# A change to a kernel

A Trainium2 kernel in raw Bass. Each change is traced through the code before it is run; then its result is given, and at the end why.

## The inputs

From the reference program:

~~~python
D_MODEL = 1024
BATCH = 1
SEQ = 256
DEPTH = 2
N_MEM = 256
HEAD_DIM = 64
MIX_WIDTH = D_MODEL
MEM_HEADS = 4
MEM_WIDTH = MEM_HEADS * HEAD_DIM
MAIN_WIDTH = MIX_WIDTH - MEM_WIDTH
SB_HEADS = MAIN_WIDTH // HEAD_DIM
CONV_WIDTH = 3
D_FF = -(-8 * D_MODEL // (3 * 256)) * 256
N_A_LAYERS = DEPTH // 2
N_B_LAYERS = DEPTH - N_A_LAYERS
BLOCK_Q = 128
EPS = 1e-6
CHUNK = 64
N_META = 16
Q_BLOCK = 128
N_MIXERS = 3
NEG_INF = -1e30
REL_BUCKETS = 32
REL_MAX_DIST = 128
REL_HEADS = 16
D_FF_2 = 2816
A_HEADS = 8
A_HD = 64
A_VD = 2 * A_HD
B_HEADS = 16
B_Q_RANK = 256
B_KV_RANK = 256
B_VD = 64
IDX_HEADS = 8
IDX_DIM = 64
TOPK_MAX = 256
C_Q_HEADS = 16
C_KV_HEADS = 2
C_GROUP = C_Q_HEADS // C_KV_HEADS
C_HD = 64
WINDOW = 128
WINDOW_CHUNKS = -(-WINDOW // CHUNK)
C_BEHIND = WINDOW_CHUNKS * CHUNK
_drawn_inputs = setup_inputs
def setup_inputs(seed=0):
    out = dict(first_inputs(seed))
    for name, value in second_inputs(seed + 1).items():
        if name != "x":
            out[name + "_2"] = value
    return out
def setup_inputs(seed=0):
    import zlib
    import numpy as np
    out = dict(_drawn_inputs(seed))
    spreads = {}
    factors = {'kv_norm': 2.742, 'mem_norm': 5.979, 'b_q_norm_2': 8.0}
    for name, (base, spread) in spreads.items():
        noise = np.random.default_rng([zlib.crc32(name.encode()), seed]).standard_normal(out[name].shape)
        drawn = base * np.exp(spread * noise) if base else spread * noise
        out[name] = __import__('jax').numpy.asarray(drawn.astype(out[name].dtype))
    for name, factor in factors.items():
        out[name] = (out[name] * factor).astype(out[name].dtype)
    return out
~~~

## The kernel

This version passes the check below. Parts that the changes do not touch are left out, as marked.

~~~python
from contextlib import ExitStack
import numpy as np
import concourse.bass as bass
from concourse import mybir
F32 = mybir.dt.float32
F32R = mybir.dt.float32r
ACT = mybir.ActivationFunctionType
ALU = mybir.AluOpType
AX = mybir.AxisListType
P = 128
D = 1024
KT = D // P
SEQ = 256
META = 16
TOK = META + SEQ
REAL = slice(META, TOK)
ALL = slice(0, TOK)
F = 2816
# ... lines 19 to 22 left out
MEM = 256
# ... lines 24 to 28 left out
SLOT = 3 * KT * P
# ... lines 30 to 32 left out
COL_A, COL_B, COL_M = slice(0, KEYS_A), slice(KEYS_A, KEYS_A + TOK), slice(KEYS_A + TOK, KEYS_A + TOK + META)
LOG = KEYS_A + TOK + META
LOGB = KEYS_A + TOK
KEY_TILES = (slice(0, META), QA, QB)
# ... lines 37 to 47 left out
        self.name, self.count, self.dmas, self.size, self.first = name, count, dmas, size, None
class Chunks:
    def __init__(self, stages):
        self.stages, self.at, self.landed = stages, [], []
        total = [0, 0]
        for st in stages:
# ... lines 54 to 60 stand in the diff
    triple = KT * P * 3
    names = [("mem0", 2, 3, triple), ("conv", MT, 3, triple), ("wo0", 4, 2, 2 * KT * P),
             ("up0", FT, 2, 2 * KT * P), ("down0", KT, 1, F),
             ("mem1", 2, 3, triple), ("stick", MT, 3, triple), ("wo1", 4, 2, 2 * KT * P),
# ... lines 65 to 73 left out
def two_blocks(nc, A, out):
    st, chunks = plan()
    ctx = ExitStack()
    def sb(name, shape, dt=F32, where=ctx):
        return where.enter_context(nc.sbuf_tensor(name, shape, dt))
    def sem(name):
        return ctx.enter_context(nc.semaphore(name))
    with ctx:
# ... lines 82 to 84 left out
        raw = [sb(f"raw{s}", [P, SLOT]) for s in range(2)]
        w_hi = [sb(f"w_hi{s}", [P, SLOT], F32R) for s in range(2)]
        w_lo = [sb(f"w_lo{s}", [P, SLOT], F32R) for s in range(2)]
        rstd, lnv, ssq, sq = sb("rstd", [P, TOK]), sb("lnv", [P, TOK]), sb("ssq", [P, TOK]), sb("sq", [P, 2, TOK])
        ident, ones, halves, tri = (sb(n, [P, P]) for n in ("ident", "ones", "halves", "tri"))
        eps, gains, small = sb("eps", [P, 1]), sb("gains", [P, P + KT]), sb("small", [P, 4])
# ... lines 91 to 93 left out
        with ExitStack() as one:
# ... lines 95 to 100 left out
            with ExitStack() as ph:
                xin, memin = sb("xin", [P, 2, D], F32, ph), sb("memin", [P, 2, D], F32, ph)
                metain = sb("metain", [META, D], F32, ph)
                vecs, vecs2 = sb("vecs", [P, P], F32, ph), sb("vecs2", [4, P], F32, ph)
            with ExitStack() as ph:
                qkv = sb("qkv", [P, 2, 3, SEQ], F32, ph)
                cu, cy = sb("cu", [P, 2, SEQ + 2], F32, ph), sb("cy", [P, 2, SEQ], F32, ph)
                vn, pm, ptm = sb("vn", [P, 2, P], F32, ph), sb("pm", [P, 4, MEM], F32, ph), sb("ptm", [P, 2, 2 * SEQ], F32, ph)
# ... lines 109 to 115 stand in the diff
            act2_hi, act2_lo = sb("act2_hi", [P, FT, TOK], F32R, ph), sb("act2_lo", [P, FT, TOK], F32R, ph)
            gate2, up2 = sb("gate2", [P, 2, TOK], F32, ph), sb("up2", [P, 2, TOK], F32, ph)
        with ExitStack() as ph:
            aqkv = sb("aqkv", [P, 2, 3, TOK], F32, ph)
# ... lines 120 to 147 left out
        bank = ctx.enter_context(nc.psum_tensor("bank", [P, 8, 512], F32))
        scratch = nc.dram_tensor("bias_rows", [HEADS, SPAN], F32, kind="Internal").ap()
        skewed = nc.dram_tensor("bias_copies", [P, HEADS, SPAN], F32, kind="Internal").ap()
        landed = [sem(f"landed{s}") for s in range(2)]
        head_ready, rest_ready = sem("head_ready"), sem("rest_ready")
# ... lines 153 to 158 stand in the diff
        mem_in = [sem(f"mem_in{half}") for half in range(2)]
        rb_in, rows_built, rows_stored, rows_copied = (sem(n) for n in ("rb_in", "rows_built", "rows_stored", "rows_copied"))
        uv_in, bias_cleared, bias_in, bias_ready = sem("uv_in"), sem("bias_cleared"), sem("bias_in"), sem("bias_ready")
        ident_ready, consts, causal_ready = sem("ident_ready"), sem("consts"), sem("causal_ready")
        vecs_turned, gains_ready, meta_turned = sem("vecs_turned"), sem("gains_ready"), sem("meta_turned")
        turned, meta_hi, input_ready = sem("turned"), sem("meta_hi"), sem("input_ready")
        lam_dots, lam_exp = sem("lam_dots"), sem("lam_exp")
        sq_ready, ssq_ready, xg_hi_ready, xg_ready = sem("sq_ready"), sem("ssq_ready"), sem("xg_hi_ready"), sem("xg_ready")
        stats_done, ln_done, rstd_ready = sem("stats_done"), sem("ln_done"), sem("rstd_ready")
        gate_ready, silu_ready = sem("gate_ready"), sem("silu_ready")
        act_full, act_hi_ready, act_ready = sem("act_full"), sem("act_hi_ready"), sem("act_ready")
        y_full, y_hi_ready, y_ready = sem("y_full"), sem("y_hi_ready"), sem("y_ready")
        v_turned, v_ready, o_done = sem("v_turned"), sem("v_ready"), sem("o_done")
        m_scores, m_max, m_exp, m_probs = sem("m_scores"), sem("m_max"), sem("m_exp"), sem("m_probs")
        m_turned, m_pt = sem("m_turned"), sem("m_pt")
        s_scores, s_masked, s_log, s_soft = sem("s_scores"), sem("s_masked"), sem("s_log"), sem("s_soft")
        s_tails, s_loga, s_probs = sem("s_tails"), sem("s_loga"), sem("s_probs")
        a_sq, a_sums, a_rms, a_qk, a_vt, a_v = (sem(n) for n in ("a_sq", "a_sums", "a_rms", "a_qk", "a_vt", "a_v"))
        a_logits, a_max, a_exp, a_pd, a_turned, a_pt = (sem(n) for n in ("a_logits", "a_max", "a_exp", "a_pd", "a_turned", "a_pt"))
        a_o, a_osq, a_osum, a_orms, a_oy = (sem(n) for n in ("a_o", "a_osq", "a_osum", "a_orms", "a_oy"))
        i_cqs, i_cq_sum, i_rcq, i_cq, i_cq_hi, i_cq_ready = (sem(n) for n in ("i_cqs", "i_cq_sum", "i_rcq", "i_cq", "i_cq_hi", "i_cq_ready"))
# ... lines 180 to 187 left out
        prep_cols = [slice(0, MEM)] + [REAL] * 5 + [ALL] * 5 + [REAL]
# ... lines 189 to 195 left out
        def width(c):
            return c.stop - c.start
# ... lines 198 to 212 left out
        def mem_exps(q):
            return bank[:, 4 + q // 2, (q % 2) * MEM:(q % 2 + 1) * MEM]
        soft_tail = bank[:, 4:6, 0:384]
# ... lines 216 to 222 stand in the diff
                self.prep = feeds - 1
                self.hi, self.lo, self.gate, self.up, self.act_cols = hi, lo, gate, up, act_cols
                self.ups, self.downs = st[f"up{n}"], st[f"down{n}"]
# ... lines 226 to 255 left out
        def _(sp):
            def tiles(w, lo=0, hi=None):
                w = w if hi is None else w[:, lo:hi]
                return w.rearrange("(k p) (j n) -> p k j n", p=P, n=P)
            def pick(v, j):
                return v[:, :, j, :] if isinstance(j, int) else v[:, :, bass.ds(j, 1), :].rearrange("p k a n -> p k (a n)")
            def part(s, q, n=KT * P):
                return raw[s][:, q * n:(q + 1) * n].rearrange("p (k n) -> p k n", n=P)
            def free(stage, c):
                g = stage.first + c
                if not isinstance(g, int) or g >= 2:
                    sp.wait_ge(rest_ready, g - 1)
            def load(stage, c, s, *sources):
                slot = (stage.first + s) % 2
                free(stage, c)
                for q, src in enumerate(sources):
# ... lines 272 to 280 stand in the diff
                    load(outs[n][0], c, c % 2, pick(v, 2 * c), pick(v, 2 * c + 1))
            def feed_forward(f, gate, up, down, beside=None):
                for first, last, also in ((0, 8, beside), (8, FT // 2, None)):
# ... lines 284 to 289 left out
                with sp.Fori(0, KT // 2) as i:
                    for s in range(2):
                        slot = (f.downs.first + s) % 2
                        free(f.downs, 2 * i + s)
                        sp.dma_start(raw[slot][:, 0:F].rearrange("p (k n) -> p k n", n=P),
                                     pick(v, 2 * i + s)).then_inc(landed[slot], 16)
            def x_input():
                sp.dma_start(xin[:, :, :], A["x"][0].rearrange("(t p) n -> p t n", p=P)).then_inc(x_in, 16)
            def other_vectors():
                for w, r in ((A["ffn_norm"], G_FFN), (A["final_norm"], G_FINAL), (A["ln_ffn1_2"], G_FFN1), (A["ln_mix_2"], G_LNMIX),
                             (A["ln_ffn2_2"], G_FFN2), (A["conv_w"][0], G_CONV), (A["b_latent_norm_2"][0], G_LATENT), (A["b_q_norm_2"][0], G_BQ)):
                    src = rows_of(w)
# ... lines 302 to 367 left out
        def _(gp):
            steps = [0]
            def settle(ins):
                steps[0] += 1
                ins.then_inc(g_step, 1)
                gp.wait_ge(g_step, steps[0])
            def split(g, a, b):
                slot, t = g % 2, slice(a, b)
                gp.wait_ge(head_ready, g + 1)
                return gp.tensor_tensor(w_lo[slot][:, t], raw[slot][:, t], w_hi[slot][:, t].bitcast(F32), ALU.subtract)
# ... lines 378 to 386 left out
            settle(gp.memset(halves[0:HD, 0:HD], 1.0))
            settle(gp.memset(halves[HD:P, HD:P], 1.0))
            settle(gp.memset(vis[0:HD, META + HD:KEYS_A], NEG))
# ... lines 390 to 404 stand in the diff
                    with gp.Fori(0, KT // 2) as i:
                        for s in range(2):
                            sum_squares(e, 2 * i + s, s)
            def input_sums():
                clear_ssq(5)
# ... lines 410 to 427 stand in the diff
            gp.dma_start(rbT[:, :], A["rel_bias_2"].rearrange("b h -> h b"), allow_slow_non_contiguous=True).then_inc(rb_in, 16)
            gp.wait_ge(rb_in, 16)
            for a, b, bucket in BUCKETS:
# ... lines 431 to 434 left out
            def feed_forward(f):
                with gp.Fori(0, FT // 2) as i:
                    for s in range(2):
# ... lines 438 to 443 left out
                        gp.tensor_tensor(tile(f.lo, c, f.act_cols), up, tile(f.hi, c, f.act_cols).bitcast(F32),
                                         ALU.subtract).then_inc(act_ready, 1)
# ... lines 446 to 521 left out
        def _(act):
            steps = [0]
            def settle(ins):
                steps[0] += 1
                ins.then_inc(a_step, 1)
                act.wait_ge(a_step, steps[0])
            def tables(name):
                act.preload_act_table_set(name)
            def split(stage, pair, s):
                g, slot = stage.first + 2 * pair + s, (stage.first + s) % 2
                act.wait_ge(landed[slot], landed_at(stage, pair, s))
                if not isinstance(g, int) or g >= 2:
                    act.wait_ge(weights_used, g - 1)
                act.activation(w_hi[slot][:, 0:stage.size], raw[slot][:, 0:stage.size], ACT.Copy).then_inc(head_ready, 1)
            def split_ahead(g):
# ... lines 537 to 549 stand in the diff
                    if t == len(prep_targets[e]) - 1:
                        ins.then_inc(xg_hi_ready, 1)
            def prepare(e, d, s, src):
                square(e, d, s, src)
                gained(e, d, src)
            def inverse_rms(e):
                c = prep_cols[e]
                act.wait_ge(stats_done, e + 1)
                act.activation(lnv[:, c], stats_bank(e), ACT.Ln, bias=eps[:, 0:1], scale=1.0 / D).then_inc(ln_done, 1)
                act.wait_ge(ln_done, e + 1)
                act.activation(rstd_m[:, c] if e == 0 else rstd[:, c], lnv[:, c], ACT.Exp, scale=-0.5).then_inc(rstd_ready, 1)
            def y_head(n, d, c, src):
                act.activation(y_hi[:, d, c], src, ACT.Copy).then_inc(y_hi_ready, 1)
            def tile_ahead(stage):
                g, (_, pair, s) = stage.first + 2, place(stage.first + 2)
                act.wait_ge(landed[g % 2], landed_at(stage, pair, s))
                act.wait_ge(weights_used, g - 3)
                act.activation(w_hi[g % 2][:, AHEAD], raw[g % 2][:, 0:KT * P], ACT.Copy).then_inc(tile_head, 1)
            for w, r in ((A["mix_norm"], G_MIX), (A["kv_norm"], G_KV), (A["mem_norm"], G_MEM)):
# ... lines 569 to 592 stand in the diff
            def mem_chain(u):
                act.wait_ge(m_max, u + 1)
                for q in range(4):
                    exps = mem_exps(q)
# ... lines 597 to 600 left out
                act.activation(ptm[:, :, :], bank[:, 6:8, :], ACT.Copy).then_inc(m_pt, 1)
            def split_first_tile(g):
                act.wait_ge(landed[g % 2], chunks.landed[g])
                act.wait_ge(weights_used, g - 1)
                act.activation(w_hi[g % 2][:, 0:KT * P], raw[g % 2][:, 0:KT * P], ACT.Copy).then_inc(stick_head, 1)
            def split_others(g):
                t = slice(KT * P, place(g)[0].size)
                act.activation(w_hi[g % 2][:, t], raw[g % 2][:, t], ACT.Copy).then_inc(head_ready, 1)
            def stick_chain(u):
# ... lines 610 to 612 left out
                act.activation(soft_tail, sl[:, :, :], ACT.Ln, bias=ones[:, 0:1]).then_inc(s_log, 1)
# ... lines 614 to 617 left out
            def pair_end(n, d):
                act.wait_ge(o_done, n + 1)
                act.activation(y_hi[:, d, REAL], bank[:, 3, 0:SEQ], ACT.Copy).then_inc(y_hi_ready, 1)
            def first_mixers(layer):
                m = st[f"mem{layer}"]
                for c in range(2 + MT):
                    if layer and c >= 2:
                        split_first_tile(m.first + c + 2)
# ... lines 626 to 632 stand in the diff
                        pair_end(attends("mem", 2 * layer + c), 6 + c)
                    elif layer:
                        stick_chain(c - 2)
                        if c == MT + 1:
                            tile_ahead(st["wo1"])
                        pair_end(attends("stick", c - 2), c - 2)
                    else:
                        act.wait_ge(y_full, c - 1)
                        act.activation(y_hi[:, c - 2, REAL], cy[:, c % 2, :], ACT.Copy).then_inc(y_hi_ready, 1)
                if not layer:
                    tile_ahead(st["wo0"])
            def diff_mixer():
                first = st["diff"].first
                def head_of_output(b):
                    act.wait_ge(a_oy, b + 1)
                    act.activation(y_hi[:, b, :], oy[:, :], ACT.Copy).then_inc(y_hi_ready, 1)
# ... lines 649 to 717 left out
            def values(n):
                act.wait_ge(i_vb, n + 1)
                k, half = width(KEY_TILES[n // 2]), n % 2
# ... lines 721 to 761 left out
            def second_tile(stage):
                g, t = stage.first + 2, slice(KT * P, 2 * KT * P)
                act.wait_ge(weights_used, g - 1)
                act.activation(w_hi[g % 2][:, t], raw[g % 2][:, t], ACT.Copy).then_inc(head_ready, 1)
            def out_projection(n):
                stage, e, c, _ = outs[n]
                for i in range(4):
# ... lines 769 to 774 left out
                    for d in (2 * i, 2 * i + 1):
                        if i < 3:
                            prepare(e, d, d % 2, x[:, d, c])
                        else:
                            gained(e, d, x[:, d, c])
# ... lines 780 to 786 stand in the diff
            def input_rms():
                act.wait_ge(stats_done, 6)
                act.activation(lnv[:, REAL], stats_bank(5), ACT.Ln, bias=eps[:, 0:1], scale=1.0 / D).then_inc(ln_done, 1)
                act.wait_ge(ln_done, 6)
                act.activation(final_rstd[:, REAL], lnv[:, REAL], ACT.Exp, scale=-0.5).then_inc(rstd_ready, 1)
                act.wait_ge(input_ready, 1)
                act.activation(lnv[:, :], input_ssq, ACT.Ln, bias=eps[:, 0:1], scale=1.0 / D).then_inc(ln_done, 1)
                act.wait_ge(ln_done, 7)
                act.activation(rstd[:, :], lnv[:, :], ACT.Exp, scale=-0.5).then_inc(rstd_ready, 1)
            def feed_forward(f):
# ... lines 797 to 803 left out
                def split_halves():
                    slot, n = downs.first % 2, F // 2
                    act.wait_ge(landed[slot], landed_at(downs, 0, 0))
# ... lines 807 to 867 left out
        def _(v):
            steps = [0]
            def settle(ins):
                steps[0] += 1
                ins.then_inc(v_step, 1)
                v.wait_ge(v_step, steps[0])
            def split(stage, pair, s):
                g, slot, n = stage.first + 2 * pair + s, (stage.first + s) % 2, stage.size
                v.wait_ge(head_ready, g + 1)
                v.tensor_tensor(w_lo[slot][:, 0:n], raw[slot][:, 0:n], w_hi[slot][:, 0:n].bitcast(F32), ALU.subtract).then_inc(rest_ready, 1)
# ... lines 878 to 880 left out
            def prepare(e, d, s, src):
                if prep_targets[e]:
                    v.wait_ge(xg_hi_ready, xg_first[e] + (d // 2 * 2 + 2 if e < 2 else d + 1))
                for t, (hi, lo, gain, cols) in enumerate(prep_targets[e]):
                    ins = v.scalar_tensor_tensor(out=tile(lo, d, cols), in0=src, scalar=column(gains, gain + d),
                                                 in1=tile(hi, d, cols).bitcast(F32), op0=ALU.mult, op1=ALU.subtract)
                    if t == len(prep_targets[e]) - 1:
                        ins.then_inc(xg_ready, 1)
            def tile_ahead(n):
                slot = (outs[n][0].first + 2) % 2
                v.wait_ge(tile_head, (3, 4, 6, 7)[n])
                v.tensor_tensor(w_lo[slot][:, AHEAD], raw[slot][:, 0:KT * P], w_hi[slot][:, AHEAD].bitcast(F32),
                                ALU.subtract).then_inc(tile_rest, 1)
            def first_tile_of(g):
                t = slice(0, KT * P)
                v.wait_ge(head_ready, g + 1)
                v.tensor_tensor(w_lo[g % 2][:, t], raw[g % 2][:, t], w_hi[g % 2][:, t].bitcast(F32), ALU.subtract).then_inc(tile_rest, 1)
# ... lines 898 to 928 stand in the diff
            def lambda_ends():
                v.wait_ge(lam_exp, 1)
                settle(v.tensor_tensor(lam[:, :], edots[:, 0:1], edots[:, 1:2], ALU.subtract))
                settle(v.tensor_scalar(lam[:, :], lam[:, :], 0.8 - 0.6, -1.0, ALU.add, ALU.mult))
# ... lines 933 to 942 left out
            def mem_chain(u, take, split_next):
                v.wait_ge(m_scores, u + 1)
                v.tensor_reduce(nm1[:, :], bank[:, 4:6, :].rearrange("p e (t m) -> p (e t) m", m=MEM), AX.X, ALU.max, negate=True).then_inc(m_max, 1)
# ... lines 946 to 980 left out
            def first_mixers(layer, e):
                m, main = st[f"mem{layer}"], st["stick" if layer else "conv"]
                y0 = KT * layer
                v.wait_ge(rstd_ready, e + 1 if layer else 1)
                if not layer:
                    v.memset(cu[:, :, 0:2], 0.0)
                def take_part(u, p):
                    if u < 2:
                        factor, scale = (rstd_m[:, :], None) if p < 2 else (rstd[:, REAL], HD ** -0.5)
                        take(m, u, p, qkv[:, u % 2, (1, 2, 0)[p], :], bank[:, p, 0:SEQ], factor, scale)
                    elif u < 2 + MT:
                        take(main, u - 2, p, qkv[:, u % 2, p, :], bank[:, p, 0:SEQ], rstd[:, REAL])
# ... lines 993 to 1001 stand in the diff
                    def split_next():
                        if c + 2 not in SHARED[layer]:
                            if c + 1 in SHARED[layer] or not layer and c == 0:
                                v.wait_ge(rest_ready, m.first + c + 2)
# ... lines 1006 to 1013 stand in the diff
                        if c == MT + 1:
                            tile_ahead(1)
                        pair_end(y0 + c, c - 2)
                    else:
# ... lines 1018 to 1023 left out
                        v.tensor_tensor(y_lo[:, c - 2, REAL], cy[:, c % 2, :], y_hi[:, c - 2, REAL].bitcast(F32), ALU.subtract).then_inc(y_ready, 1)
# ... lines 1025 to 1027 left out
            def diff_mixer():
                stage = st["diff"]
                tiles = tuple(enumerate((COL_A, COL_B, COL_M)))
                v.wait_ge(rstd_ready, 8)
# ... lines 1032 to 1085 left out
            def index():
# ... lines 1087 to 1119 left out
                tiles = tuple(enumerate((COL_A, COL_B)))
# ... lines 1121 to 1140 left out
            def pick_mixer():
                index()
                first = st["uq"].first
                tiles = [(t, col, e) for t, col in enumerate((COL_A, COL_B)) for e in range(2)]
                for i in range(2, 11):
# ... lines 1146 to 1170 left out
                    if b >= 0:
                        v.wait_ge(y_hi_ready, 3 * KT + b + 1)
                        v.tensor_tensor(y_lo[:, b, REAL], bank[:, 2, HD:HD + SEQ], y_hi[:, b, REAL].bitcast(F32),
                                        ALU.subtract).then_inc(y_ready, 1)
# ... lines 1175 to 1177 left out
            def second_tile(n):
                g, t = outs[n][0].first + 2, slice(KT * P, 2 * KT * P)
                v.wait_ge(head_ready, g + 1)
                v.wait_ge(rest_ready, g)
                v.tensor_tensor(w_lo[g % 2][:, t], raw[g % 2][:, t], w_hi[g % 2][:, t].bitcast(F32), ALU.subtract).then_inc(rest_ready, 1)
            def out_projection(n):
                stage, e, c, _ = outs[n]
                for i in range(4):
# ... lines 1186 to 1189 left out
                        second_tile(n)
                    elif i < 3:
                        split_ahead(stage.first + i)
# ... lines 1193 to 1199 stand in the diff
                v.wait_ge(stats_done, 7)
                v.wait_ge(rstd_ready, 6)
                settle(v.tensor_tensor(input_ssq, stats_bank(6), final_rstd, ALU.mult))
                v.tensor_tensor(input_ssq, input_ssq, final_rstd, ALU.mult).then_inc(input_ready, 1)
                first_tile_of(st["up2"].first + 2)
            def feed_forward(f, before_last=None):
# ... lines 1206 to 1209 left out
                v.wait_ge(rstd_ready, f.prep + 1)
# ... lines 1211 to 1214 left out
                def split_halves():
                    slot, half = downs.first % 2, F // 2
# ... lines 1217 to 1261 left out
                down(KT - 2, 0, lambda: split_ahead(downs.first + KT - 2))
                if before_last:
                    before_last()
# ... lines 1265 to 1270 stand in the diff
            first_mixers(1, 3)
            out_projection(1)
            feed_forward(ffns[1])
# ... lines 1274 to 1286 left out
        def _(pe):
            mm = pe.matmul
            def product(to, slot, at, moving, cols, order=range(KT), before=None, start=True, stop=True):
                hi, lo = moving
                for i, k in enumerate(order):
                    if before:
                        before(i, k)
                    w = slice(at + k * P, at + (k + 1) * P)
                    mm(to, lhsT=w_hi[slot][:, w], rhs=hi[:, k, cols], start=start and i == 0, stop=False)
# ... lines 1296 to 1311 stand in the diff
                mm(stats_bank(6)[:, REAL], lhsT=ones[:, :], rhs=gated_ssq, start=True, stop=True).then_inc(stats_done, 1)
            def turn(to, src, rows=P):
                return pe.transpose(out=to, in_=src, identity=ident[0:rows, 0:rows])
            pe.wait_ge(ident_ready, 1)
            for _ in range(12):
# ... lines 1317 to 1340 stand in the diff
                for d in range(KT):
                    ins = turn(bank[:, 5, d * META:(d + 1) * META], metain[:, d * P:(d + 1) * P], META)
                ins.then_inc(meta_turned, 1)
            def half(e):
# ... lines 1345 to 1400 left out
                    ins.then_inc(o_done, 1)
                return [scores, lambda: turn_values(g, q), tails, outputs]
            def mixer_part(stage, u, p, moving, cols, before=None, tiles=range(KT)):
# ... lines 1404 to 1409 stand in the diff
                    if g:
                        pe.wait_ge(drained, g)
                elif n not in (0, 8, 16):
                    pe.wait_ge(parts_read, 2 * n - 1 + p)
                ins = product(bank[:, p, 0:width(cols)], g % 2, p * KT * P, moving, cols, tiles, before, 0 in tiles, KT - 1 in tiles)
                if KT - 1 in tiles:
                    ins.then_inc(parts if p < 2 else weights_used, 1)
            def first_mixers(layer, e):
                m, main = st[f"mem{layer}"], st["stick" if layer else "conv"]
                mems, own, shared = ((mg_hi, mg_lo), slice(0, MEM)), (xg, REAL), ((kv_hi, kv_lo), slice(0, SEQ))
                steps = [None] * 4
                for u in range(3 + MT):
                    g, n = m.first + u, KT * layer + u
                    for p in range(3):
# ... lines 1424 to 1443 stand in the diff
                            early(layer, 3)
                    if u < 2:
                        steps = mem_steps(2 * layer + u, g, u % 2, mixer_order(m, u), n)
                    else:
                        steps = stick_steps(u - 2, g, u % 2, mixer_order(main, u - 2), n) if layer and u < 2 + MT else [None] * 4
            def diff_steps(h):
                q = h % 2
                def sums():
# ... lines 1452 to 1493 left out
            def diff_mixer():
                stage, steps = st["diff"], [diff_steps(h) for h in range(8)]
                for i in range(8):
                    def part(p, tiles=range(KT)):
                        mixer_part(stage, i, p, xg, ALL, operand(7) if i == 0 and p == 0 else None, tiles)
                        if i == 0 and p == 0:
                            stats(7)
                    sums, turn_values, logits, _, _, _ = steps[i - 1] if i else [None] * 6
# ... lines 1502 to 1506 left out
                sums, turn_values, logits, turn_probs, outputs, out_sums = steps[7]
# ... lines 1508 to 1600 left out
            def pick_steps(c):
                def logits():
# ... lines 1603 to 1609 left out
                    for e in range(2):
                        for t, col in enumerate((COL_A, COL_B)):
                            for r in range(2):
                                ins = mm(bank[:, 3 + e, col], lhsT=queries(c)[:, 2 * e + r, t * P:(t + 1) * P], rhs=kk[:, r, 0:width(col)],
                                         start=r == 0, stop=r == 1)
                                if e == late:
# ... lines 1616 to 1619 left out
                                    sums = mm(bank[:, 5, 384 + n:385 + n], lhsT=qs[:, n // 2 * 2, n % 2 * P:(n % 2 + 1) * P], rhs=ones[:, 0:1],
# ... lines 1621 to 1797 left out
~~~

## The check

Each version is built for the chip and then run in the instruction-level simulator with its race detector on. The run must end, and the outputs must be finite and agree with the reference within bounds. A version can fail by a data race, a semaphore race, a deadlock, NaN or inf, wrong values, a read of memory that it has not written, or a refusal by the build. The simulator fills memory that was never written with NaN and refuses most reads of bytes that still belong to an earlier tile.

## Change 1, to the kernel above

~~~diff
--- before.py
+++ after.py
@@ -54,7 +54,7 @@
             st.first = len(self.at)
             for i in range(st.count):
                 g = len(self.at)
-                total[g % 2] += 16 * st.dmas
+                total[g % 2] += 16 * st.dmas if g else 0
                 self.at.append((st, i))
                 self.landed.append(total[g % 2])
 def plan():
@@ -109,7 +109,9 @@
                 nm1, sm1, rs1 = (sb(n, [P, 4], F32, ph) for n in ("nm1", "sm1", "rs1"))
                 zm, sl, spl = (sb(n, [P, 2, 384], F32, ph) for n in ("zm", "sl", "spl"))
                 causal = sb("causal", [P, 384], F32, ph)
-                first_sq = sb("first_sq", [P, KT, SEQ], F32, ph)
+                row_sq = sb("row_sq", [P, 2, D], F32, ph)
+                row_sums, row_sum = sb("row_sums", [P, 2, 2], F32, ph), sb("row_sum", [P, 2], F32, ph)
+                diag = sb("diag", [P, 2, 2, P], F32, ph)
                 rbT, brow = sb("rbT", [HEADS, 32], F32, ph), sb("brow", [HEADS, SPAN], F32, ph)
         bias = sb("bias", [P, HEADS, LOG])
         with ExitStack() as ph:
@@ -153,6 +155,10 @@
         half_head, half_rest = sem("half_head"), sem("half_rest")
         tile_head, tile_rest = sem("tile_head"), sem("tile_rest")
         stick_head = sem("stick_head")
+        first_in = [sem(f"first_in{q}") for q in range(3)]
+        second_head, second_rest = sem("second_head"), sem("second_rest")
+        rows_summed, diag_ready = sem("rows_summed"), sem("diag_ready")
+        x_copied, others_read = sem("x_copied"), sem("others_read")
         weights_used, drained = sem("weights_used"), sem("drained")
         parts, parts_read = sem("parts"), sem("parts_read")
         x_in, meta_in, vec_first, vec_in = (sem(n) for n in ("x_in", "meta_in", "vec_first", "vec_in"))
@@ -216,7 +222,11 @@
         def input_tile(n):
             return bank[:, n // 2, (n % 2) * SEQ:(n % 2 + 1) * SEQ]
         def stats_bank(e):
-            return bank[:, {0: 3, 6: 6}.get(e, 7), 0:width(prep_cols[e])]
+            if e == 0:
+                return bank[:, 7, MEM:2 * MEM]
+            return bank[:, {1: 3, 6: 6}.get(e, 7), 0:width(prep_cols[e])]
+        def summed(e):
+            return KT * (e - 2)
         class FeedForward:
             def __init__(self, n, cols, feeds, scale, hi, lo, gate, up, act_cols):
                 self.n, self.cols, self.feeds, self.scale = n, cols, feeds, scale
@@ -272,9 +282,13 @@
                     sp.dma_start(part(slot, q), src).then_inc(landed[slot], 16)
             def mixer(stage, *columns):
                 for c in range(stage.count):
-                    load(stage, c, c % 2, *(pick(v, j + c) for v, j in columns))
-                    if stage is st["mem0"]:
-                        (x_input if c == 0 else other_vectors)()
+                    if c or stage is not st["mem0"]:
+                        load(stage, c, c % 2, *(pick(v, j + c) for v, j in columns))
+                        continue
+                    for q, (v, j) in enumerate(columns):
+                        sp.dma_start(part(0, q), pick(v, j)).then_inc(first_in[q], 16)
+                        if q < 2:
+                            (x_input, other_vectors)[q]()
             def out_projection(n, w):
                 v = tiles(w)
                 for c in range(4):
@@ -390,15 +404,14 @@
             settle(gp.memset(vis[0:HD, KEYS_A + TOK - HD:LOGB], NEG))
             gp.sem_inc(consts, 1)
             def clear_ssq(e):
-                if e:
-                    gp.wait_ge(stats_done, e)
+                gp.wait_ge(stats_done, e)
                 settle(gp.memset(ssq[:, :], 0.0))
-            def sum_squares(e, d, s, squares=None):
-                n, c = KT * e + d, prep_cols[e]
+            def sum_squares(e, d, s):
+                n, c = summed(e) + d, prep_cols[e]
                 gp.wait_ge(sq_ready, n + 1)
                 if not isinstance(n, int) or n >= 1:
                     gp.wait_ge(ssq_ready, n)
-                gp.tensor_tensor(ssq[:, c], ssq[:, c], sq[:, s, c] if squares is None else squares, ALU.add).then_inc(ssq_ready, 1)
+                gp.tensor_tensor(ssq[:, c], ssq[:, c], sq[:, s, c], ALU.add).then_inc(ssq_ready, 1)
             def sums(e):
                 if e < PREPS:
                     clear_ssq(e)
@@ -410,18 +423,14 @@
                 settle(gp.memset(gated_ssq, 0.0))
                 with gp.Fori(0, KT // 2) as i:
                     for s in range(2):
-                        n = 5 * KT + 2 * (2 * i + s)
+                        n = summed(5) + 2 * (2 * i + s)
                         gp.wait_ge(sq_ready, n + 1)
                         gp.wait_ge(ssq_ready, n)
                         gp.tensor_tensor(ssq[:, REAL], ssq[:, REAL], sq[:, s, REAL], ALU.add).then_inc(ssq_ready, 1)
                         gp.wait_ge(sq_ready, n + 2)
                         gp.tensor_tensor(gated_ssq, gated_ssq, gated_sq[:, s, :], ALU.add).then_inc(ssq_ready, 1)
-            for e in range(2):
-                clear_ssq(e)
-                for d in range(KT):
-                    sum_squares(e, d, d % 2, first_sq[:, d, :])
             n = KT * P
-            gp.wait_ge(rest_ready, 1)
+            split(0, 2 * n, 3 * n).then_inc(rest_ready, 1)
             split(1, n, 2 * n)
             gp.wait_ge(tile_rest, first_tiles(st["mem0"], 1))
             split(1, 2 * n, 3 * n).then_inc(rest_ready, 1)
@@ -537,13 +546,10 @@
                 if g + 2 < len(chunks.at):
                     split(*place(g + 2))
             def square(e, d, s, src):
-                n = KT * e + d
-                if e >= 2:
+                n = summed(e) + d
+                if not isinstance(n, int) or n >= 2:
                     act.wait_ge(ssq_ready, n - 1)
-                elif e == 1:
-                    act.wait_ge(ssq_ready, d + 1)
-                squares = sq[:, s, prep_cols[e]] if e >= 2 else first_sq[:, d, :]
-                act.activation(squares, src, ACT.Square).then_inc(sq_ready, 1)
+                act.activation(sq[:, s, prep_cols[e]], src, ACT.Square).then_inc(sq_ready, 1)
             def gained(e, d, src):
                 for t, (hi, _, gain, c) in enumerate(prep_targets[e]):
                     ins = act.activation(tile(hi, d, c), src, ACT.Copy, scale=column(gains, gain + d))
@@ -569,24 +575,40 @@
                 src = rows_of(w)
                 act.dma_start(vecs[r:r + src.shape[0], :], src).then_inc(vec_first, 16)
             tables("natural_log_exp_and_others")
+            def first_tile_head(q, signal):
+                t = slice(q * KT * P, (q + 1) * KT * P)
+                act.wait_ge(first_in[q], 16)
+                act.activation(w_hi[0][:, t], raw[0][:, t], ACT.Copy).then_inc(signal, 1)
+            for half in range(2):
+                c = slice(half * (D // 2), (half + 1) * (D // 2))
+                act.wait_ge(mem_in[half], 16)
+                for t in range(2):
+                    act.activation(row_sq[:, t, c], memin[:, t, c], ACT.Square, accum_out=row_sums[:, half, t:t + 1]).then_inc(rows_summed, 1)
             act.wait_ge(gains_ready, 1)
             act.wait_ge(consts, 1)
-            def split_first(g):
-                act.wait_ge(landed[g], chunks.landed[g])
-                for a, b, signal in ((0, 1, tile_head), (1, 3, head_ready)):
-                    t = slice(a * KT * P, b * KT * P)
-                    act.activation(w_hi[g][:, t], raw[g][:, t], ACT.Copy).then_inc(signal, 1)
             for d in range(KT):
                 act.wait_ge(turned, d // 2 + 1)
-                prepare(0, d, d % 2, input_tile(d))
-            split_first(0)
+                gained(0, d, input_tile(d))
+                if d == KT // 2 - 1:
+                    first_tile_head(0, tile_head)
+            inverse_rms(0)
+            first_tile_head(1, second_head)
+            act.wait_ge(x_in, 16)
+            act.wait_ge(rows_summed, 4)
+            for t in range(2):
+                act.activation(row_sq[:, t, :], xin[:, t, :], ACT.Square, accum_out=row_sum[:, t:t + 1]).then_inc(rows_summed, 1)
             for d in range(KT):
                 act.wait_ge(turned, (KT + d) // 2 + 1)
-                prepare(1, d, d % 2, input_tile(KT + d))
-                if d == KT // 2:
-                    inverse_rms(0)
-            split_first(1)
+                gained(1, d, input_tile(KT + d))
+            first_tile_head(2, head_ready)
+            for d in (0, 1, 6, 7):
+                ins = act.activation(x[:, d, REAL], input_tile(KT + d), ACT.Copy)
+            ins.then_inc(x_copied, 1)
             inverse_rms(1)
+            act.wait_ge(landed[1], chunks.landed[1])
+            for a, b, signal in ((0, 1, tile_head), (1, 3, head_ready)):
+                t = slice(a * KT * P, b * KT * P)
+                act.activation(w_hi[1][:, t], raw[1][:, t], ACT.Copy).then_inc(signal, 1)
             def values_turned(n):
                 act.wait_ge(v_turned, n + 1)
                 act.activation(vn[:, :, :], bank[:, 6, 0:2 * P].rearrange("p (a b) -> p a b", b=P), ACT.Copy).then_inc(v_ready, 1)
@@ -626,7 +648,7 @@
                     else:
                         split_ahead(m.first + c)
                     if c < 2:
-                        if not layer and c == 0:
+                        if not layer and c == 1:
                             act.wait_ge(lam_dots, 1)
                             act.activation(edots[:, :], dots[:, :], ACT.Exp).then_inc(lam_exp, 1)
                         mem_chain(2 * layer + c)
@@ -780,7 +802,7 @@
                 split_ahead(stage.first + 3)
             def prepare_input(d, s):
                 src = tile(x, d, REAL)
-                act.wait_ge(ssq_ready, 5 * KT + 2 * d - 2)
+                act.wait_ge(ssq_ready, summed(5) + 2 * d - 2)
                 act.activation(sq[:, s, REAL], src, ACT.Square).then_inc(sq_ready, 1)
                 act.activation(gated_sq[:, s, :], src, ACT.Square, scale=column(gains, G_FINAL + d)).then_inc(sq_ready, 1)
                 act.activation(tile(xg_hi, d, REAL), src, ACT.Copy, scale=column(gains, G_REBASE + d)).then_inc(xg_hi_ready, 1)
@@ -898,31 +920,46 @@
             v.wait_ge(vecs_turned, 1)
             v.tensor_copy(gains[:, 0:G_FIRST], bank[:, 7, 0:G_FIRST]).then_inc(gains_ready, 1)
             v.wait_ge(gains_ready, 1)
-            for d in range(KT):
-                prepare(0, d, d % 2, input_tile(d))
             first_tile = slice(0, KT * P)
             def split_first_tile(g):
                 v.wait_ge(tile_head, g + 1)
                 v.tensor_tensor(w_lo[g][:, first_tile], raw[g][:, first_tile], w_hi[g][:, first_tile].bitcast(F32),
                                 ALU.subtract).then_inc(tile_rest, 1)
+            def spread(e, sums):
+                for t in range(2):
+                    ins = v.tensor_scalar(diag[:, e, t, :], ident[:, :], sums[:, t:t + 1], None, ALU.mult)
+                ins.then_inc(diag_ready, 1)
+            v.wait_ge(rows_summed, 4)
+            settle(v.tensor_tensor(row_sums[:, 0, :], row_sums[:, 0, :], row_sums[:, 1, :], ALU.add))
+            spread(0, row_sums[:, 0, :])
+            for d in range(KT // 2):
+                prepare(0, d, d % 2, input_tile(d))
             split_first_tile(0)
-            v.wait_ge(head_ready, 1)
-            others = slice(KT * P, 3 * KT * P)
-            v.tensor_tensor(w_lo[0][:, others], raw[0][:, others], w_hi[0][:, others].bitcast(F32), ALU.subtract).then_inc(rest_ready, 1)
+            for d in range(KT // 2, KT):
+                prepare(0, d, d % 2, input_tile(d))
+            second_tile_of = slice(KT * P, 2 * KT * P)
+            v.wait_ge(second_head, 1)
+            v.tensor_tensor(w_lo[0][:, second_tile_of], raw[0][:, second_tile_of], w_hi[0][:, second_tile_of].bitcast(F32),
+                            ALU.subtract).then_inc(second_rest, 1)
+            v.wait_ge(rows_summed, 6)
+            spread(1, row_sum)
             for d in range(KT):
-                v.wait_ge(xg_hi_ready, KT + d // 2 * 2 + 2)
-                v.tensor_copy(x[:, d, REAL], input_tile(KT + d))
                 prepare(1, d, d % 2, input_tile(KT + d))
-            split_first_tile(1)
-            def other_inputs():
+            def copy_x():
+                for d in range(2, 6):
+                    ins = v.tensor_copy(x[:, d, REAL], input_tile(KT + d))
+                ins.then_inc(x_copied, 1)
+            def copy_others():
                 v.wait_ge(vecs_turned, 2)
                 v.tensor_copy(gains[:, G_FIRST:P], bank[:, 6, G_FIRST:P])
-                settle(v.tensor_copy(small[:, 0:3], bank[:, 6, P:P + 3]))
+                v.tensor_copy(small[:, 0:3], bank[:, 6, P:P + 3])
+                v.wait_ge(meta_turned, 1)
+                settle(v.tensor_copy(x[:, :, 0:META], bank[:, 5, 0:KT * META].rearrange("p (d m) -> p d m", m=META)))
+                v.sem_inc(others_read, 1)
+            def other_inputs():
                 v.tensor_scalar(small[:, 0:1], small[:, 0:1], 0.8, None, ALU.mult)
                 v.tensor_tensor(gains[:, G_REBASE:G_REBASE + KT], gains[:, G_FINAL:G_FINAL + KT], gains[:, G_FFN1:G_FFN1 + KT], ALU.mult)
                 v.tensor_scalar(small[:, 1:2], small[:, 1:2], HD ** -0.5, None, ALU.mult).then_inc(gains_ready, 1)
-                v.wait_ge(meta_turned, 1)
-                v.tensor_copy(x[:, :, 0:META], bank[:, 5, 0:KT * META].rearrange("p (d m) -> p d m", m=META))
                 v.tensor_tensor(lprod[:, 0, :], lamb[:, 0, :], lamb[:, 1, :], ALU.mult)
                 settle(v.tensor_tensor(lprod[:, 1, :], lamb[:, 2, :], lamb[:, 3, :], ALU.mult))
                 v.tensor_reduce(dots[:, :], lprod[:, :, :], AX.X, ALU.add).then_inc(lam_dots, 1)
@@ -993,9 +1030,12 @@
                 take_part(0, 0)
                 take_part(0, 1)
                 if not layer:
-                    other_inputs()
+                    copy_x()
                 v.wait_ge(rstd_ready, e + 1)
                 take_part(0, 2)
+                if not layer:
+                    copy_others()
+                    split_first_tile(1)
                 for c in range(2 + MT):
                     def next_part(p):
                         take_part(c + 1, p)
@@ -1006,8 +1046,8 @@
                             split_ahead(m.first + c)
                     if c < 2:
                         mem_chain(2 * layer + c, next_part, split_next)
-                        if not layer and c == 0:
-                            lambda_ends()
+                        if not layer:
+                            (other_inputs if c == 0 else lambda_ends)()
                         pair_end(y0 + c, 6 + c)
                     elif layer:
                         stick_chain(c - 2, next_part)
@@ -1193,7 +1233,7 @@
                     for d in ((), range(4), (4, 5), (6, 7))[i]:
                         prepare(e, d, d % 2, x[:, d, c])
                 for d in (6, 7):
-                    v.wait_ge(ssq_ready, KT * e + d - 1)
+                    v.wait_ge(ssq_ready, summed(e) + d - 1)
                     v.tensor_tensor(sq[:, d % 2, c], x[:, d, c], x[:, d, c], ALU.mult).then_inc(sq_ready, 1)
                 split_ahead(stage.first + 3)
             def input_rms():
@@ -1265,6 +1305,7 @@
                 down(KT - 1, 1)
                 split_ahead(downs.first + KT - 1)
             first_mixers(0, 1)
+            v.wait_ge(x_copied, 2)
             out_projection(0)
             v.wait_ge(rows_stored, 16)
             feed_forward(ffns[0])
@@ -1296,16 +1337,17 @@
                     mm(to, lhsT=w_hi[slot][:, w], rhs=lo[:, k, cols], start=False, stop=False)
                     ins = mm(to, lhsT=w_lo[slot][:, w], rhs=hi[:, k, cols], start=False, stop=stop and i == len(order) - 1)
                 return ins
+            def memory_operand(i, k):
+                pe.wait_ge(xg_ready, max(k + 1, 2))
             def operand(e):
                 return lambda i, k: pe.wait_ge(xg_ready, xg_first[e] + k + 1)
             def stats(e):
                 c = prep_cols[e]
-                pe.wait_ge(ssq_ready, KT * (e + 1))
-                if e:
-                    pe.wait_ge(rstd_ready, e)
+                pe.wait_ge(ssq_ready, summed(e + 1))
+                pe.wait_ge(rstd_ready, e)
                 mm(stats_bank(e), lhsT=ones[:, :], rhs=ssq[:, c], start=True, stop=True).then_inc(stats_done, 1)
             def input_stats():
-                pe.wait_ge(ssq_ready, 7 * KT)
+                pe.wait_ge(ssq_ready, summed(7))
                 pe.wait_ge(rstd_ready, 5)
                 mm(stats_bank(5), lhsT=ones[:, :], rhs=ssq[:, REAL], start=True, stop=True).then_inc(stats_done, 1)
                 mm(stats_bank(6)[:, 0:META], lhsT=ones[:, :], rhs=meta_ssq, start=True, stop=True)
@@ -1317,24 +1359,31 @@
                 turn(bank[:, 6, 0:P], ident[:, :])
             pe.wait_ge(vec_first, 48)
             turn(bank[:, 7, 0:G_FIRST], vecs[0:G_FIRST, :], G_FIRST).then_inc(vecs_turned, 1)
-            for n in range(2 * KT):
-                d, src = n % KT, (memin, xin)[n // KT]
-                if n < KT and d % (KT // 2) == 0:
-                    pe.wait_ge(mem_in[d // (KT // 2)], 16)
-                if n == KT:
-                    pe.wait_ge(x_in, 16)
-                if n == 2 * KT - 2:
-                    pe.wait_ge(gains_ready, 1)
+            def turn_inputs(n, src):
                 for t in range(2):
-                    ins = turn(input_tile(n)[:, t * P:(t + 1) * P], src[:, t, d * P:(d + 1) * P])
+                    ins = turn(input_tile(n)[:, t * P:(t + 1) * P], src[:, t, n % KT * P:(n % KT + 1) * P])
                 if n % 2:
                     ins.then_inc(turned, 1)
+            for n in range(KT):
+                if n % (KT // 2) == 0:
+                    pe.wait_ge(mem_in[n // (KT // 2)], 16)
+                turn_inputs(n, memin)
+            def row_stats(e):
+                pe.wait_ge(diag_ready, e + 1)
+                for t in range(2):
+                    ins = mm(stats_bank(e)[:, t * P:(t + 1) * P], lhsT=ones[:, :], rhs=diag[:, e, t, :], start=True, stop=True)
+                ins.then_inc(stats_done, 1)
             pe.wait_ge(consts, 1)
-            pe.wait_ge(xg_ready, KT)
-            stats(0)
+            row_stats(0)
+            def x_turned():
+                pe.wait_ge(x_in, 16)
+                pe.wait_ge(rstd_ready, 1)
+                for n in range(KT, 2 * KT):
+                    turn_inputs(n, xin)
+                row_stats(1)
             def other_inputs():
                 pe.wait_ge(vec_in, 16 * 14)
-                pe.wait_ge(xg_ready, 2 * KT)
+                pe.wait_ge(x_copied, 2)
                 turn(bank[:, 6, 0:P], vecs[:, :])
                 turn(bank[:, 6, P:P + 3], vecs2[0:3, :], 3).then_inc(vecs_turned, 1)
                 pe.wait_ge(meta_in, 16)
@@ -1404,6 +1453,8 @@
                 g, n = stage.first + u, mixer_order(stage, u)
                 if p == 0 and (stage.name == "mem0" or stage.name == "diff" and u >= 2):
                     pe.wait_ge(tile_rest, first_tiles(stage, u))
+                elif g == 0:
+                    pe.wait_ge(second_rest if p == 1 else rest_ready, 1)
                 elif p < 2:
                     pe.wait_ge(rest_ready, g + 1)
                 if p == 2:
@@ -1424,20 +1475,23 @@
                         if steps[0] and p == 0 and u != 1:
                             steps[0]()
                         if u == 1 and p == 0:
-                            tiles = 3 if layer else 6
+                            tiles = 3 if layer else 4
                             mixer_part(m, u, p, *mems, tiles=range(tiles))
+                            if not layer:
+                                pe.wait_ge(others_read, 1)
                             steps[0]()
                             mixer_part(m, u, p, *mems, tiles=range(tiles, KT))
                         elif u < 2:
-                            mixer_part(m, u, p, *(mems if p < 2 else own), before=operand(e) if u == 0 and p == 2 else None)
+                            before = operand(e) if p == 2 else memory_operand if p == 0 and not layer else None
+                            mixer_part(m, u, p, *(mems if p < 2 else own), before=before if u == 0 else None)
                         elif u < 2 + MT:
                             mixer_part(main, u - 2, p, *(shared if p and layer else own))
                         else:
                             early(layer, p, range(EARLY if layer or p == 2 else EARLY + 1))
-                        if u == 0 and p == (0 if layer else 2):
+                        if u == 0 and layer and p == 0:
                             stats(e)
-                            if not layer:
-                                other_inputs()
+                        if u == 0 and not layer and p in (0, 2):
+                            (other_inputs if p else x_turned)()
                         if steps[p + 1]:
                             steps[p + 1]()
                         if u == 2 + MT and layer and p == 2:
~~~

### Trace

Step 1. The hunks in order.
- `Chunks`: chunk 0 no longer adds to slot 0's `landed` total.
- Buffers: `first_sq` goes; `row_sq`, `row_sums`, `row_sum`, `diag` come.
- Semaphores: `first_in`, `second_head`, `second_rest`, `rows_summed`, `diag_ready`, `x_copied`, `others_read`.
- `stats_bank`: preparation 0 moves to bank 7 columns 256:512, preparation 1 to bank 3. `summed(e)` rebases the sum counts.
- sp: chunk 0 arrives in three pieces, each with its own semaphore.
- gp: sums for e = 0, 1 are gone; gp now splits the third tile of chunk 0 and signals `rest_ready`.
- act: row squares with accumulators, separate tile heads, and copies of `x` for d = 0, 1, 6, 7.
- act: the lambda exponent moves to c = 1; `prepare_input` is rebased.
- v: diagonals, the second tile's low part, `copy_x` for d = 2..5, `copy_others`, and later `other_inputs` and `lambda_ends`.
- pe: `row_stats`, `x_turned` after part 0, new operand waits, `others_read` in u = 1.

Step 2. Counts of `landed`. Chunk 0 uses `first_in[q]`, each 16 from one DMA. Chunk 2 is conv's first, three DMAs, so its total is 48 and slot 0 has received exactly 48. Chunk 1 keeps 48 on slot 1. The counts agree.

Step 3. Memory statistics. Act puts four increments on `rows_summed`; v waits for 4, adds the halves through `settle`, and writes `diag[:, 0]`. PE waits `diag_ready` 1 and writes bank 7. Could v still be copying gains out of bank 7? v waited `gains_ready` 1 before `spread`, so that read is complete. Act reads the bank in `inverse_rms(0)` and raises `rstd_ready` 1; `x_turned` waits for it before overwriting bank 7. The product of ones with a diagonal matrix gives every output row the row sums, which is the value the old sums gave. This part holds.

Step 4. Part 0 of chunk 0 writes bank 0, which held input tiles 0 and 1. `memory_operand` waits `max(k + 1, 2)`: k=0 waits 2, k=3 waits 4, k=7 waits 8. v prepares only after act's pair, so both tiles of bank 0 are read. After k=7 all of banks 0 to 3 are free, so parts 1 and 2 and `row_stats(1)` in bank 3 are safe.

Step 5. Is there a cycle? PE part 0 needs `tile_rest` 1, which v gives after d = 0..3; act gives `tile_head` after its d = 3. `x_turned` needs `rstd_ready` 1, which act gives after `stats_done` 1, issued by PE before part 0. `row_stats(1)` needs `diag_ready` 2, from `rows_summed` 6, raised before act waits for turned x tiles. Part 1 needs `second_rest`; part 2 needs gp's `rest_ready` 1, from `head_ready` 1. No cycle appears in these.

Step 6. Banks 4 to 7 with the x tiles. Input tile 8+d lies in bank 4 + d//2. v's `prepare(1, d)` waits for `xg_hi_ready` up to the end of the pair, so it reads a bank after both of act's `gained` reads. Act now reads these banks a second time:
`for d in (0, 1, 6, 7): ins = act.activation(x[:, d, REAL], input_tile(KT + d), ACT.Copy)`.
d=0,1 read bank 4; d=6,7 read bank 7. What holds act back until v has left those banks? Before the loop act does `gained(1, 7, ...)` and `first_tile_head(2, head_ready)`, whose only wait is `first_in[2]`. Neither waits on `xg_ready`. Act's wait on `turned` 8 depends on PE, which waited for `xg_ready` 8 from preparation 0 and for `rstd_ready`, not for anything of preparation 1.

Step 7. Followed for d=7. Act signals the last `xg_hi_ready`, splits the third tile, then copies bank 4 and bank 7. v is released by that same last signal to run `prepare(1, 6)` and `prepare(1, 7)` on bank 7. After the signal the two streams have no edge between them. v may also be late: it has the second tile's subtraction and `spread(1)` before its first x preparation, so bank 4 is exposed too. The Trainium skill's PSUM page says ScalarE and VectorE reads of one bank and quadrant collide, reads against reads included. v's `copy_x` stays on banks 5 and 6, so it does not meet act's copies. The preparation reads do.

Step 8. The raw slot. Chunk 2's load into `raw[0]` passes `free` with `sp.wait_ge(rest_ready, 1)`. Formerly v raised that count after reading tiles 1 and 2 itself. Now gp raises it: `split(0, 2 * n, 3 * n).then_inc(rest_ready, 1)`, after only `head_ready` 1. v reads `raw[0][:, second_tile_of]` and raises `second_rest`. Does gp or sp wait for `second_rest`? In the printed lines only PE does, in `mixer_part` at p = 1.

Step 9. An indirect edge for that read is sought. `head_ready` 1 comes from act after `turned` 8. PE's `turned` 8 follows part 0, which needs v's `xg_ready` 8; that v instruction stands before the second tile's subtraction, not after it. `diag_ready` 2 would order it, but `row_stats(1)` waits for that after the turns have already signalled. Hence the DMA of chunk 2 into all of `raw[0]` is not ordered after v's read of the second tile. Sp lines between the two mixers are left out and could hold another wait. In time the chain through act is long, so real overlap is unlikely, but the order is missing from the printed code. The first tile's read is older: v issues it before the preparation of d = 4..7. Gp's own read is covered by its own increment.

Step 10. Remaining waits. `other_inputs` on PE waits `x_copied` 2, one each from act and v, before writing banks 6 and 5; v has finished its preparations by then. v reads them in `copy_others`, then raises `others_read`, and PE waits for it before `steps[0]()` writes the scores. Act's `lam_dots` wait at c = 1 follows v's `other_inputs` after its c = 0 chain, and `lambda_ends` follows at c = 1. `summed(2)` is 0, matching the removal of sixteen squares from `sq_ready` and `ssq_ready`; `square` guards n ≥ 2 with n - 1. `out_projection(0)` on v waits `x_copied` 2 before touching `x`. These close.

Step 11. Space and operands. `row_sq` is 8192 bytes per partition, the same as `first_sq`; `diag` adds 2048 and the sums 24. The total cannot be formed from the printed lines. `diag` and `ones` are both F32 and the accumulators are in SBUF, so the operands look legal.

Step 12. Weighing. Two missing orders are found: act's copies from banks 4 and 7 against v's preparation reads of the same banks, and the reload of `raw[0]` against v's second-tile read. Values would be right if timing is kind, and no hang is seen. The bank conflict comes first and rests entirely on printed lines. The forecast is that the race detector stops this version on an unordered pair.

Verdict before the run: it fails with a data race (chance of passing: 17 in 100).

### Result

The version failed with a data race.

~~~text
PsumBankConflict: PSUM bank conflict (core 0): DVE READ(bank) and the earlier Activation READ(bank) both use PSUM bank 4, partitions 0-31, and nothing orders them: the earlier instruction is Activation instruction #32 and engine DVE is only synchronized with Activation instructions through #23.
Prior Instruction I-1669 : ACT Activation out=[dt.float32@x_set+288:[[2176, 128], [1, 256]]] in=[dt.float32@bank_set+2304:[[4096, 128], [1, 256]], 0, 1, 0] func=ActivationFunctionType.Copy 
Current Instruction I-3602 : DVE TensorScalarPtr wait:S[xg_hi_ready]>=10 out=[dt.float32r@xg_lo_set+16:[[2176, 128], [1, 256]]] in=[dt.float32@bank_set+2048:[[4096, 128], [1, 256]], dt.float32@gains_set:[[136, 128], [1, 1]], dt.float32@xg_hi_set+16:[[2176, 128], [1, 256]]] op0=AluOpType.mult reverse0=False op1=AluOpType.subtract reverse1=False apply_transpose=False is_tensor_scalar_addr=False is_scalar_tensor_tensor=True is_tensor_tensor_scan=False negate_second_output=False  update:S[xg_ready]++1
Prior Instruction Traceback:
  File
~~~

## Trying a fix

Steps 6 and 7 found it: Activation #32 is the loop's `d=0` copy from bank 4, DVE's `prepare(1, 0)` is I-3602, and the edge stops at Activation #23. Steps 8 and 9 found a second missing order, `raw[0]`'s reload against the second-tile read. Both are mended.

~~~diff
--- before.py
+++ after.py
@@ -431,4 +431,5 @@
                         gp.tensor_tensor(gated_ssq, gated_ssq, gated_sq[:, s, :], ALU.add).then_inc(ssq_ready, 1)
             n = KT * P
+            gp.wait_ge(second_rest, 1)
             split(0, 2 * n, 3 * n).then_inc(rest_ready, 1)
             split(1, n, 2 * n)
@@ -602,4 +603,5 @@
                 gained(1, d, input_tile(KT + d))
             first_tile_head(2, head_ready)
+            act.wait_ge(xg_ready, 2 * KT)
             for d in (0, 1, 6, 7):
                 ins = act.activation(x[:, d, REAL], input_tile(KT + d), ACT.Copy)
~~~

`xg_ready` reaches 16 only after v's last preparation read, so act's copies follow it; those preparations need only act signals raised earlier. `rest_ready` 1 now follows `second_rest`, so the reload follows v's read. v raises `second_rest` without anything that gp does after its new wait, so neither wait closes a cycle. No counts or space change. The first failure stopped the run early, so later banks, aliased buffers and left-out waits remain the risk. Chance of passing: 72 in 100.

The patched version passed the check.

The run confirms that the patched version passes; it was not run on a chip. The try's "the loop's `d=0` copy" is false: `bank_set+2304` is tile 9, so d = 1. The patch cures the bank race with more order than needed, since 10 would serve the two copies from bank 4 and only those from bank 7 need 16. The gp hunk, not proven alone, also holds back gp's split.

## Why change 1 failed

The rule that decides the case is in the message and in the Trainium skill's PSUM page: two engines that use one bank and quadrant at the same time collide, reads against reads included, so something must order them. In the passing kernel Activation's reads of an x tile all came before its `xg_hi_ready` signal, and DVE alone copied `x`. A chip would be exposed to an error and wrong data whenever the reads overlap; not run.

The trace in hindsight. Steps 6 and 7 decided it: they name the copies, the missing wait on `xg_ready`, and bank 4 exposed because DVE is late. The bank 7 pair is not in the message, but the same added wait covers it.

Steps 8 and 9 named a second fault, the reload of `raw[0]` against DVE's second-tile read. No run reported it. The patched version orders that pair through gp: `rest_ready` 1 now comes after `second_rest`, and DVE's first-tile read stands earlier in its own program order. The fault is likely rather than shown, because sp lines between the mixers are left out, as step 9 says.

Step 11 could form no space total; the run got past the build.

To carry over. When a copy out of PSUM moves from one engine to another, check that its reads are ordered, before or after, against every other engine's reads of the same bank and quadrant, since two reads collide as well. When the increment that frees a buffer moves to another engine, check that every remaining read is still ordered before the reload.
